# A change to a kernel

A Trainium2 kernel in raw Bass. Each change is traced through the code before it is run; then its result is given, and at the end why.

## The inputs

From the reference program:

~~~python
D_MODEL = 1024
BATCH = 1
SEQ = 128
DEPTH = 1
DEC_BATCH = 1
DEC_SEQ = 1024
PAST_LEN = 256
GRID_W = 64
CONV_W = D_MODEL // 2
DN_HEADS = 4
DK = 128
DV = 128
QK_W = DN_HEADS * DK
V_W = DN_HEADS * DV
D_MIX = CONV_W + V_W
D_FF = ((8 * D_MODEL // 3 + 127) // 128) * 128
CHUNK = 64
EPS = 1e-6
IN_COLS = 3 * CONV_W + 2 * QK_W + 2 * V_W + 4 * DN_HEADS
kernel_name = "hybrid_conv_gdn_diffusion_step"
_drawn_inputs = setup_inputs
def setup_inputs(seed: int = 0) -> dict:
    key = jax.random.key(seed)
    ks = jax.random.split(key, 24)
    nrm = lambda k, shape, s: jax.random.normal(k, shape, jnp.float32) * s
    dt = jnp.exp(jax.random.uniform(ks[10], (DEPTH, 2, DN_HEADS), jnp.float32,
                                    np.log(1e-3), np.log(1e-1)))
    return {
        "x_prompt": nrm(ks[0], (BATCH, SEQ, D_MODEL), 1.0),
        "x_sample": nrm(ks[1], (DEC_BATCH, DEC_SEQ, D_MODEL), 1.0),
        "state_deltanet": nrm(ks[2], (DEC_BATCH, DEPTH, 2, DN_HEADS, DK, DV), 0.3),
        "c": nrm(ks[3], (DEC_BATCH, D_MODEL), 1.0),
        "c_ctx": nrm(ks[4], (D_MODEL,), 1.0),
        "w_ada": nrm(ks[5], (DEPTH, D_MODEL, 6 * D_MODEL), 0.5 * D_MODEL ** -0.5),
        "b_ada": nrm(ks[6], (DEPTH, 6 * D_MODEL), 0.02),
        "norm1_w": 1.0 + nrm(ks[7], (DEPTH, D_MODEL), 0.02),
        "w_in": nrm(ks[8], (DEPTH, D_MODEL, IN_COLS), D_MODEL ** -0.5),
        "conv_a_w": nrm(ks[9], (DEPTH, 3, CONV_W), 0.5),
        "qkv_conv_w": nrm(ks[11], (DEPTH, 3, 2 * QK_W + V_W), 0.5),
        "a_log": jnp.log(jax.random.uniform(ks[12], (DEPTH, 2, DN_HEADS), jnp.float32, 1.0, 16.0)),
        "dt_bias": dt + jnp.log(-jnp.expm1(-dt)),
        "o_norm_w": 1.0 + nrm(ks[13], (DEPTH, DV), 0.02),
        "w_out": nrm(ks[14], (DEPTH, D_MIX, D_MODEL), D_MIX ** -0.5),
        "norm2_w": 1.0 + nrm(ks[15], (DEPTH, D_MODEL), 0.02),
        "w_up": nrm(ks[16], (DEPTH, D_MODEL, 2 * D_FF), D_MODEL ** -0.5),
        "ffn_conv_w": nrm(ks[17], (DEPTH, 3, 3, D_FF), 1.0 / 3.0),
        "w_down": nrm(ks[18], (DEPTH, D_FF, D_MODEL), D_FF ** -0.5),
        "final_norm_w": 1.0 + nrm(ks[19], (D_MODEL,), 0.02),
    }
def setup_inputs(seed=0):
    import zlib
    import numpy as np
    out = dict(_drawn_inputs(seed))
    spreads = {}
    factors = {'state_deltanet': 2.838, 'o_norm_w': 22.394, 'norm2_w': 8.0, 'final_norm_w': 8.153}
    for name, (base, spread) in spreads.items():
        noise = np.random.default_rng([zlib.crc32(name.encode()), seed]).standard_normal(out[name].shape)
        drawn = base * np.exp(spread * noise) if base else spread * noise
        out[name] = __import__('jax').numpy.asarray(drawn.astype(out[name].dtype))
    for name, factor in factors.items():
        out[name] = (out[name] * factor).astype(out[name].dtype)
    return out
~~~

## The kernel

This version passes the check below. Parts that the changes do not touch are left out, as marked.

~~~python
import numpy as np
import concourse.bass as bass
from concourse import mybir
from concourse.alu_op_type import AluOpType as ALU
F32 = mybir.dt.float32
F32R = mybir.dt.float32r
I32 = mybir.dt.int32
ACT = mybir.ActivationFunctionType
P = 128
D = 1024
KT = D // P
LAT, CTX = 1024, 128
T = LAT + CTX
TW = 384
NT = T // TW
# ... lines 16 to 23 left out
C_BADA, C_N1, C_N2, C_NF, C_CA, C_QK, C_ON, C_C, C_CC, C_FFN = 0, 48, 56, 64, 72, 84, 120, 121, 129, 137
# ... lines 25 to 28 left out
MATS = ["ident", "ones", "UI", "LI", "US", "LS", "CB0", "CB1", "E0", "E1", "I0", "I1", "D32", "OU", "OL"]
C_SUB = C_MAT + len(MATS) * P
Q = 32
N_CONST = C_SUB + 3 * Q
# ... lines 33 to 38 left out
GROUPS = 5
# ... lines 40 to 43 left out
U_FFN = U_OUT + N_OUT
U_TAIL = U_FFN + 1 + 12 * GROUPS
N_SPLIT = U_TAIL + 5
B_FFN = U_FFN
B_TAIL = B_FFN + 1 + 16 * GROUPS
B_NORM = 16
N_UNITS = N_ADA + N_SPLIT
def constants():
    p, f = np.meshgrid(np.arange(P), np.arange(P), indexing="ij")
    same = (p // CH) == (f // CH)
    m = {"ident": p == f, "ones": p >= 0, "UI": same & (p <= f), "LI": same & (p >= f),
# ... lines 55 to 84 left out
def build(nc, const, preds, xT, s0, wts, y_out, s_out, yc_d, g_d):
# ... lines 86 to 88 left out
    def place(name, shape, dt, off=None):
        n = 4
        for s in shape[1:]:
            n *= s
        if off is None:
            off = at[0]
            at[0] += (n + 31) // 32 * 32
        return nc.alloc_sbuf_tensor_at(name, shape, dt, offset=off)
    cst = place("cst", [P, N_CONST], F32)
    prd = place("prd", [P, 2 * len(LEVELS), Q], I32)
    mod = place("mod", [P, 48, 2], F32)
    sc1 = place("sc1", [P, KT, 2], F32)
    sc2 = place("sc2", [P, KT, 2], F32)
    scT = place("scT", [P, KT, 2], F32)
# ... lines 103 to 110 left out
    def blk(n):
        return R0 + n * BLK
    assert blk(35) < 229344
    hH = place("hH", [P, KT, T], F32R, blk(0))
    hL = place("hL", [P, KT, T], F32R, blk(8))
    X = place("X", [P, KT, T], F32, blk(16))
    QKV = place("QKV", [P, 12, T], F32, blk(16))
    sq = place("sq", [P, 2, T], F32, blk(28))
    rstd = place("rstd", [P, T], F32, blk(30))
    ub = place("ub", [P, 2, T], F32, blk(31))
    ss = place("ss", [P, T], F32, blk(15))
# ... lines 122 to 148 left out
    dl = []
# ... lines 150 to 158 left out
    for d in range(2):
# ... lines 160 to 163 left out
        for nm in ("Sa", "Sb"):
            b[nm] = tail_place(f"{nm}{d}", [P, H, P])
        b["QE"], b["Xf"], b["vb"] = b["kbg"], b["A"], b["R1"]
        for nm in ("T", "Tt", "X"):
# ... lines 168 to 170 left out
        dl.append(b)
# ... lines 172 to 174 left out
    pH = place("pH", [P, 4, T], F32R, blk(24))
    pL = place("pL", [P, 4, T], F32R, blk(28))
    GS = (ROWS + 2) * (GRID + 2)
    G = place("G", [P, GS + ZC], F32, blk(32))
    fa = place("fa", [P, 2, T], F32, blk(32) + ((GS + ZC) * 4 + 31) // 32 * 32)
    sq2 = place("sq2", [P, 2, T], F32, blk(24))
    rstd2 = place("rstd2", [P, T], F32, blk(26))
    ub2 = place("ub2", [P, 2, T], F32, blk(27))
    ss2 = place("ss2", [P, T], F32, blk(29))
# ... lines 184 to 190 stand in the diff
        return cst[:, k:k + P]
    def pred(level, upper):
        return prd[:, 2 * level + upper, :]
    def bank3(side, n):
# ... lines 195 to 206 stand in the diff
        dot[0] += 1
        o = dots[0:1, dot[0]:dot[0] + 1]
        if eng is nc.gpsimd:
            nc.gpsimd.tensor_tensor(o, biases[0:1, 0:1], biases[0:1, 0:1], ALU.add)
        else:
            nc.vector.memset(o, 0.0)
    def units(eng, lo, hi, body):
        n = (hi - lo) // 4
        if n > 1:
# ... lines 216 to 240 left out
    with nc.Block() as block:
        @block.sync
        def _(sp):
            sp.dma_start(cst[:], const).then_inc(s["cst_in"], 16)
            def load(w, w4, i):
                sp.dma_start(raw[:, w4 % RAW, :], wts[w]).then_inc(raw_in[w4 % RAW], 16)
            for w in range(RAW):
                load(w, w, 0)
            sp.dma_start(X[:, 0:4, :], xT[:, 0:4, :]).then_inc(s["x_in"], 16)
            def after_ada(w, w4, i):
                sp.wait_ge(s["ada_used"], w - RAW + 1)
                load(w, w4, i)
            def after_split(w, w4, i):
                sp.wait_ge(s["wl_ready"], w - RAW - N_ADA + 1)
                load(w, w4, i)
            units(sp, RAW, N_ADA + RAW, after_ada)
            ahead = N_ADA + U_OUT + 2 + RAW
            units(sp, N_ADA + RAW, ahead, after_split)
            for d in range(2):
                sp.wait_ge(SEM["dve", False], (TT_ - 1) * N_STEP["dve", False] + STEP["dve", "cp", d])
            sp.dma_start(og[:], g_d).then_inc(s["gt_in"], 16)
            sp.dma_start(X[:], xT).then_inc(s["x2_in"], 16)
            sp.wait_ge(SEM["dve", True], TT_ * N_STEP["dve", True])
            for d in range(2):
                sp.dma_start(s_out[:, d, :, :], dl[d]["Sa"][:]).then_inc(s[f"st_out{d}"], 16)
# ... lines 266 to 275 stand in the diff
                    scan = name.isupper()
                    if scan not in parts:
                        continue
                    t = tile if scan else (tile[0], tile[1] + 1)
                    for d in range(2):
                        def after(e, of, dd, back=0):
                            if isinstance(t[0], int) and t[1] < back:
                                return
                            n = N_STEP[e, of.isupper()]
                            eng.wait_ge(SEM[e, of.isupper()], t[0] * n + ((t[1] - back) * n + STEP[e, of, dd]))
                        stage(name, d, t, after).then_inc(SEM[me, scan], 1)
            run((0, -1), (False,))
            if ahead_of_scan:
                ahead_of_scan()
            run((0, 0), (False, True))
            with eng.Fori(1, TT_ - 2) as i:
                run((i, 0), (False, True))
            run((0, TT_ - 2), (False, True))
            if between:
                between()
            run((0, TT_ - 1), (True,))
# ... lines 297 to 303 left out
        def cols_of(t, d, lo, n):
            x = place_of(t, d)
            return slice(x * P + lo, x * P + lo + n) if isinstance(x, int) else bass.ds(x * P + lo, n)
        def at_of(x):
            return slice(x, x + 1) if isinstance(x, int) else bass.ds(x, 1)
# ... lines 309 to 321 left out
        def mask4(m):
            return mat(m).rearrange("p (b n) -> p b n", n=Q).unsqueeze(1).broadcast_to([P, H, P // Q, Q])
        def rows(k, d):
            c = k if d == 0 else 1 - k
            return c, slice(CH * c, CH * c + CH)
        GG, NG, GE, BG, BT, KE, CD0, CD1 = range(0, 32, 4)
        def delta_pool(pool):
            gp = nc.gpsimd
            def stage(name, d, t, after):
                b = dl[d]
# ... lines 332 to 336 left out
                if name == "CD":
                    after("dve", "SU1", d, 1)
                    plain(pool)
                    return gp.tensor_copy(b["cd"][:].unsqueeze(1), SC[:, at_of(place_of(t, d)), d, CD0:CD0 + 8])
                if name == "qd":
                    after("act", "eg", d)
                    after("dve", "cp", d)
                    after("pe", "O1", d, 1)
                    return gp.tensor_tensor(b["QD"][:], b["QE"][:], b["qkv"][:, 0:H, :], ALU.mult)
# ... lines 346 to 354 stand in the diff
            act.wait_ge(side_free[(N_Z - 1) % 2], (N_Z - 1) // 2 + 1)
            def stage(name, d, t, after):
                b = dl[d]
                sc = b["sc"]
                P0, P1 = 4 * d, 4 * d + 1
                if name == "eg":
                    after("pe", "gb", d)
                    after("pe", "wT", d, 1)
                    return A(b["QE"][:], heads(P0), ACT.Exp)
# ... lines 364 to 369 left out
                if name == "nc":
                    after("dve", "a", d)
                    after("pe", "y3", d, 1)
                    for q in range(0, P, Q):
                        last = A(b["X"][q:q + Q], b["A"][q:q + Q, :, q:q + Q], ACT.Copy)
# ... lines 375 to 390 left out
                if name[:2] == "xc":
                    after("pe", "x" + name[2:], d)
                    return A(b["X"][:], small(P1), ACT.Copy, scale=-1.0)
# ... lines 394 to 400 left out
            delta_run(act, "act", stage)
        def delta_dve(dve):
            V = nc.vector
            dve.wait_ge(s["prd_in"], 16)
            def stage(name, d, t, after):
                b = dl[d]
# ... lines 407 to 413 left out
                if name == "g1":
                    after("act", "eg", d)
                    after("pe", "u", d, 1)
                    return V.tensor_tensor(b["R1"][:], heads(P0), bh(mat(f"E{d}")), ALU.add)
                if name == "g2":
                    after("dve", "pt", d, 1)
                    return V.tensor_tensor(b["R2"][:], heads(P0), bh(mat(f"I{d}")), ALU.add)
# ... lines 421 to 424 left out
                    return V.tensor_tensor(b["A"][:], heads(P1), b["R1"][:], ALU.mult)
# ... lines 426 to 430 left out
                if name == "at32":
                    after("pe", "trA", d)
                    after("pe", "x3", d, 1)
                    return V.tensor_tensor(b["AT32"][:], heads(P1), bh(mat("D32")), ALU.mult)
                if name == "t0":
# ... lines 436 to 439 left out
                    return V.tensor_tensor(b["T"][:], b["X"][:], bh(cst[:, k:k + Q]), ALU.mult)
                if name == "t1":
                    after("dve", "t0", d)
                    return V.tensor_tensor(b["T"][:], b["T"][:], bh(cst[:, C_SUB:C_SUB + Q]), ALU.add)
# ... lines 444 to 485 left out
                cur, new = (b["Sa"], b["Sb"]) if k == 0 else (b["Sb"], b["Sa"])
# ... lines 487 to 506 left out
            def ahead_of_scan():
                dve.wait_ge(s["gate_out"], 16 * N_GATE)
                V.memset(oT[:], 0.0).then_inc(s["oz"], 1)
                dve.wait_ge(s["oz"], 2)
            def between():
# ... lines 512 to 514 left out
                V.memset(dl[0]["Sa"][:], 0.0)
                V.memset(dl[1]["Sa"][:], 0.0).then_inc(s["oz"], 1)
            delta_run(dve, "dve", stage, ahead_of_scan, between)
        def delta_pe(pe):
            M = nc.tensor.matmul
            def stage(name, d, t, after):
                b = dl[d]
                P0, P1, S0, S1 = range(4 * d, 4 * d + 4)
                def four(k, left, right, rows=slice(0, P)):
                    for h in range(H):
                        last = M(ps[:, k, h * P:h * P + P], left[rows, h, :],
                                 right[rows, h, :], start=True, stop=True)
                    return last
                def four_small(k, left, right):
                    for h in range(H):
                        last = M(ps[:, k, h * P:h * P + P], left[:, h, :], right.rearrange("p h n -> p (h n)"),
                                 start=True, stop=True)
                    return last
                def turn(k, x, h0=0):
                    for h in range(H):
                        last = nc.tensor.transpose(ps[:, k, h * P:h * P + P], x[:, h0 + h, :], mat("ident"))
                    return last
                q, k_ = b["qkv"][:, 0:H, :], b["qkv"][:, H:2 * H, :]
                if name == "gb":
                    after("pool", "sc", d)
                    after("act", "uc", d, 1)
                    for h in range(H):
                        last = nc.tensor.transpose(ps[:, P0, h * P:h * P + P],
                                                   b["sc"][:, GG + h:GG + h + 1].broadcast_to([P, P]), mat("ident"))
# ... lines 544 to 573 left out
                if name[0] == "y":
# ... lines 575 to 577 left out
                    return four_small(P1, b["TT"], b["X"])
# ... lines 579 to 587 left out
                cur = b["Sa"] if k == 0 else b["Sb"]
                if name[:2] == "WS":
                    after("act", "wc", d)
                    if k == 0:
                        after("dve", "SU1", d, 1)
                        if isinstance(t[0], int) and t[1] == 0:
                            pe.wait_ge(s[f"s0_in{d}"], 16)
# ... lines 595 to 608 left out
                for h in range(H):
                    last = M(ps[:, S0, h * P + c * CH:h * P + c * CH + CH], cur[:, h, :],
                             b["QD"][:, h, c * CH:c * CH + CH], start=(k == 0 and h == 0), stop=False)
                for h in range(H if k else 0):
                    last = M(ps[:, S0, h * P:h * P + P], b["vnew"][:, h, :], b["PT"][:, h, :],
                             start=False, stop=(h == H - 1))
                return last
            delta_run(pe, "pe", stage)
        @block.gpsimd
        def _(pool):
            pool.dma_start(X[:, 4:8, :], xT[:, 4:8, :]).then_inc(s["x_in1"], 16)
# ... lines 620 to 636 left out
            for g in range(N_GATE):
                w = U_GATE + g
                low(w + 2, w + 2)
                pool.wait_ge(side_free[w % 2], w // 2 + 1)
# ... lines 641 to 652 left out
            def p_low(f, slot, cnt):
                pool.wait_ge(s["pH_ready"], cnt)
                nc.gpsimd.tensor_tensor(pL[:, slot, :], fa[:, f % 2, :], pH[:, slot, :].bitcast(F32),
                                        ALU.subtract).then_inc(s["pL_ready"], 1)
# ... lines 657 to 671 left out
        def _(act):
# ... lines 673 to 675 left out
            for k, col in enumerate((C_C, C_CC)):
                last = A(scT[:, :, k], cst[:, col:col + KT], ACT.Tanh, scale=0.5)
            last.then_inc(s["act_step"], 1)
# ... lines 679 to 682 left out
                for j in range(2):
                    last = A(modrow[:, m % 2, 512 * j:512 * j + 512], ps[0:2, 4 + 2 * (m % 2) + j, :], ACT.Copy)
                last.then_inc(s["modrow_ready"], 1)
            astep = Tally(s["act_step"])
            astep.n = 1
            def square(k, b, sqb, total):
                if k == 0:
                    act.wait_ge(s["x_in"] if b < 4 else s["x_in1"], 16)
                else:
# ... lines 692 to 702 stand in the diff
                A(rs[:], rs[:], ACT.Exp, scale=-0.5).then_inc(s["rstd_ready"], 1)
            def norm_high(k, ubuf, shift):
                act.wait_ge(s["mod_ready"], 2)
                for b in range(KT):
                    act.wait_ge(s["u_ready"], 8 * k + b + 1)
                    A(hH[:, b, 0:LAT], ubuf[:, b % 2, 0:LAT], ACT.Identity, bias=mod[:, shift * 8 + b, 0:1])
                    A(hH[:, b, LAT:T], ubuf[:, b % 2, LAT:T], ACT.Identity,
                      bias=mod[:, shift * 8 + b, 1:2]).then_inc(s["hH_ready"], 1)
            for b in range(KT):
                square(0, b, sq, ss)
            ada_rows(0)
            ada_rows(1)
            norm_rstd(0, rstd, 0)
# ... lines 716 to 723 left out
            def evac_rows(side, dst_s, dst_c, row):
                per = TW // GRID
                for n in range(NT):
                    rows = min(per, ROWS - n * per)
                    A(dst_s[:, row + n * per:row + n * per + rows, 1:GRID + 1],
                      bank3(side, n)[:, 0:rows * GRID].rearrange("p (r c) -> p r c", c=GRID), ACT.Copy)
                return A(dst_c[:, 1:CTX + 1], bank3(side, NT - 1)[:, LAT - (NT - 1) * TW:TW], ACT.Copy)
# ... lines 731 to 733 left out
            def qkv_block(b, b4, i):
                act.wait_ge(s["blk_done"], b + 1)
# ... lines 736 to 738 left out
                evac_rows(b4 % 2, zs, zc, 0).then_inc(side_free[b4 % 2], 1)
# ... lines 740 to 748 left out
            def norm_qk(n):
# ... lines 750 to 752 left out
                A(qn[:], QKV[:, n, :], ACT.Square).then_inc(s["qs_ready"], 1)
                for j in range(NT):
                    act.wait_ge(s["qs_done"], NT * n + (j + 1 if j < 1 else NT))
                    A(qn[:, j * TW:j * TW + TW], ps[:, 6 + (NT * n + j) % 2, 0:TW], ACT.Ln,
                      bias=biases[:, 0:1]).then_inc(s["qs_read"], 1)
                act.wait_ge(s["qs_read"], NT * n + NT)
                A(qn[:], qn[:], ACT.Exp, scale=-0.5, bias=(biases[:, 1:2] if n < H else 0.0)).then_inc(s["qr_ready"], 1)
            b = N_QKV
            act.wait_ge(s["blk_done"], b + 1)
            high(b + 2, b + 2, 0)
            for n in range(NT):
                last = A(abT[:, n * TW:n * TW + TW], bank3(b % 2, n)[0:16], ACT.Copy)
            last.then_inc(side_free[b % 2], 1)
            for j in range(4):
                for k in range(3):
                    b = U_CONV + 3 * j + k
                    act.wait_ge(s["blk_done"], b + 1)
                    high(b + 2, b + 2, 0)
                    if k == 0:
                        if j:
                            act.wait_ge(s["yc_out1"], 16 * j)
                        for n in range(NT):
                            last = A(ccb[:, n * TW:n * TW + TW], bank3(b % 2, n), ACT.Copy)
                        last.then_inc(side_free[b % 2], 1)
                    if k == 2:
                        act.wait_ge(side_free[b % 2], b // 2 + 1)
# ... lines 779 to 784 left out
            def table_exps():
# ... lines 786 to 793 left out
                A(cst[:, C_ALOG:C_ALOG + 8], cst[:, C_ALOG:C_ALOG + 8], ACT.Exp).then_inc(s["g_act"], 1)
# ... lines 795 to 808 left out
            for g in range(N_GATE):
                b = U_GATE + g
                act.wait_ge(s["blk_done"], b + 1)
# ... lines 812 to 815 left out
                if g:
                    act.wait_ge(side_free[(b - 1) % 2], (b - 1) // 2 + 1)
                for n in range(NT):
                    last = A(tb[:, n * TW:n * TW + TW], bank3(b % 2, n), ACT.Tanh, scale=0.5)
# ... lines 820 to 826 left out
            for h in range(H):
                A(osq[:, h, :], oT[:, h, :], ACT.Square).then_inc(s["o_sq"], 1)
            for h in range(H):
                act.wait_ge(s["o_st"], h + 1)
                for n in range(NT):
                    last = A(ors[:, h, n * TW:n * TW + TW], bank3(h % 2, n), ACT.Ln, scale=1.0 / P,
                             bias=biases[:, 0:1])
                last.then_inc(s["o_ln"], 1)
            for h in range(H):
                act.wait_ge(s["o_ln"], h + 1)
                A(ors[:, h, :], ors[:, h, :], ACT.Exp, scale=-0.5).then_inc(s["o_rs"], 1)
            for h in range(H):
                act.wait_ge(s["o_m"], h + 1)
                A(hH[:, 4 + h, :], oT[:, h, :], ACT.Copy).then_inc(s["mixH"], 1)
            for b in range(U_OUT, U_FFN):
                act.wait_ge(s["blk_done"], b + 1)
                high(b + 2, b + 2, 0)
                square(1, b - U_OUT, sq2, ss2)
            norm_rstd(1, rstd2, 1)
            norm_high(1, ub2, 3)
            gs = G[:, 0:GS].rearrange("p (r c) -> p r c", c=GRID + 2)
            gc = G[:, GS:GS + ZC]
            act.wait_ge(s["ffn_init"], 1)
            def gt_block(f, side):
                if not isinstance(f, int) or f:
                    act.wait_ge(s["fc_done"], f)
                evac_rows(side, gs, gc, 1).then_inc(side_free[side], 1)
            def gelu(f, f4):
                act.wait_ge(s["fc_done"], f + 1)
                A(fa[:, f4 % 2, :], fa[:, f4 % 2, :], ACT.Gelu_apprx_tanh).then_inc(s["gelu_done"], 1)
            def p_high(f, f4, slot, side, nfree):
                act.wait_ge(side_free[side], nfree)
                A(pH[:, slot, :], fa[:, f4 % 2, :], ACT.Copy).then_inc(s["pH_ready"], 1)
            act.wait_ge(s["blk_done"], B_FFN + 1)
            high(U_FFN + 2, U_FFN + 2, 0)
            gt_block(0, B_FFN % 2)
            with act.Fori(0, GROUPS) as g:
                ub0, b0 = U_FFN + 1, B_FFN + 1
                for f in range(4):
                    act.wait_ge(s["blk_done"], g * 16 + (b0 + 2 * f + 1))
# ... lines 867 to 869 left out
                    act.wait_ge(s["blk_done"], g * 16 + (b0 + 2 * f + 2))
                    high(g * 12 + (ub0 + 2 * f + 3), ub0 + 2 * f + 3, g * 3)
                    p_high(g * 4 + f, f, f, (b0 + 2 * f + 1) % 2, g * 8 + ((b0 + 2 * f + 1) // 2 + 1))
                for j in range(4):
                    act.wait_ge(s["blk_done"], g * 16 + (b0 + 8 + 2 * j + 2))
                    high(g * 12 + (ub0 + 8 + j + 2), ub0 + 8 + j + 2, g * 3)
            f0 = 4 * GROUPS
            act.wait_ge(s["blk_done"], B_TAIL + 1)
            high(U_TAIL + 2, U_TAIL + 2, 0)
            gelu(f0, f0)
            gt_block(f0 + 1, B_TAIL % 2)
            act.wait_ge(s["blk_done"], B_TAIL + 2)
            high(U_TAIL + 3, U_TAIL + 3, 0)
            p_high(f0, f0, 0, (B_TAIL + 1) % 2, (B_TAIL + 1) // 2 + 1)
            gelu(f0 + 1, f0 + 1)
            act.wait_ge(s["blk_done"], B_TAIL + 3)
            high(U_TAIL + 4, U_TAIL + 4, 0)
            p_high(f0 + 1, f0 + 1, 1, (B_TAIL + 2) % 2, (B_TAIL + 2) // 2 + 1)
            for b in range(KT):
                square(2, b, sq3, ss3)
            norm_rstd(2, rstd3, 1)
        @block.vector
        def _(dve):
            V = nc.vector
            V.memset(biases[:, 0:1], EPS)
            V.memset(biases[:, 1:2], -0.5 * float(np.log(P)))
            V.memset(biases[:, 2:3], 1.0).then_inc(s["bias_set"], 1)
            dve.wait_ge(s["cst_in"], 16)
            V.tensor_scalar(wqk[:], cst[:, C_QK:C_QK + 36], 0.5, None, ALU.mult)
            V.tensor_scalar(onw[:], cst[:, C_ON:C_ON + 1], 0.5, None, ALU.mult).then_inc(s["oz"], 1)
            dve.wait_ge(s["act_step"], 1)
            dve.wait_ge(s["oz"], 1)
            for k, col in enumerate((C_C, C_CC)):
                last = V.scalar_tensor_tensor(scT[:, :, k], scT[:, :, k], 1.0, cst[:, col:col + KT], ALU.add, ALU.mult)
# ... lines 904 to 906 left out
            def add_bias(lo, hi, n):
                dve.wait_ge(s["modps_ready"], hi)
                V.tensor_tensor(mod[:, 8 * lo:8 * hi, :],
                                ps[:, 3, 16 * lo:16 * hi].rearrange("p (b k) -> p b k", k=2),
                                cst[:, C_BADA + 8 * lo:C_BADA + 8 * hi].unsqueeze(2).broadcast_to([P, 8 * (hi - lo), 2]),
                                ALU.add).then_inc(s["mod_ready"], 1)
                dve.wait_ge(s["mod_ready"], n)
            def scale_of(dst, row, col):
                V.scalar_tensor_tensor(dst[:], mod[:, 8 * row:8 * row + 8, :], 1.0,
                                       cst[:, col:col + 8].unsqueeze(2).broadcast_to([P, 8, 2]),
                                       ALU.add, ALU.mult).then_inc(s["mod_ready"], 1)
            def norm_apply(k, scl, ubuf, rs, shift):
                dve.wait_ge(s["rstd_ready"], k + 1)
                def u_of(b):
                    if b >= 2:
                        dve.wait_ge(s["hL_ready"], 8 * k + b - 1)
                    for which, (lo, hi) in enumerate(((0, LAT), (LAT, T))):
                        last = V.scalar_tensor_tensor(ubuf[:, b % 2, lo:hi], X[:, b, lo:hi], scl[:, b, which:which + 1],
                                                      rs[:, lo:hi], ALU.mult, ALU.mult)
                    last.then_inc(s["u_ready"], 1)
                u_of(0)
                for b in range(KT):
                    if b + 1 < KT:
                        u_of(b + 1)
                    dve.wait_ge(s["hH_ready"], 8 * k + b + 1)
                    dve.wait_ge(s["u_ready"], 8 * k + b + 1)
                    for which, (lo, hi) in enumerate(((0, LAT), (LAT, T))):
                        last = V.scalar_tensor_tensor(hL[:, b, lo:hi], ubuf[:, b % 2, lo:hi],
                                                      mod[:, shift * 8 + b, which:which + 1],
# ... lines 936 to 946 stand in the diff
            dve.wait_ge(s["mod_ready"], 2)
            norm_apply(0, sc1, ub, rstd, 0)
            add_bias(2, 6, 3)
            scale_of(sc2, 4, C_N2)
            dve.wait_ge(s["hL_ready"], 8)
            V.memset(zp[:], 0.0).then_inc(s["z_init"], 1)
            zs = zp[:, 0:ZS].rearrange("p (r c) -> p r c", c=GRID + 2)
            zc = zp[:, ZS:ZS + ZC]
            step = Tally(s["dve_step"])
# ... lines 956 to 967 left out
            def qkv_block(b, b4, chain):
                dve.wait_ge(side_free[b4 % 2], b4 // 2 + 1 if isinstance(b, int) else chain.i * 2 + b4 // 2 + 1)
# ... lines 970 to 978 left out
            chain = Tally(s["conv_step"])
# ... lines 980 to 991 left out
            for j in range(4):
# ... lines 993 to 995 left out
                dve.wait_ge(side_free[b % 2], b // 2 + 1)
                b += 1
                dve.wait_ge(s["blk_done"], b + 1)
                dve.wait_ge(s["conv_done"], N_QKV + j)
                per = TW // GRID
                for n in range(NT):
                    rows = min(per, ROWS - n * per)
                    V.tensor_tensor(zs[:, n * per:n * per + rows, 1:GRID + 1],
                                    bank3(b % 2, n)[:, 0:rows * GRID].rearrange("p (r c) -> p r c", c=GRID),
                                    ccb[:, n * TW:n * TW + rows * GRID].rearrange("p (r c) -> p r c", c=GRID), ALU.mult)
                V.tensor_tensor(zc[:, 1:CTX + 1], bank3(b % 2, NT - 1)[:, TW - CTX:TW], ccb[:, LAT:T],
                                ALU.mult).then_inc(side_free[b % 2], 1)
                dve.wait_ge(side_free[b % 2], b // 2 + 1)
                dve.wait_ge(s["qkv_done"], N_QKV)
                if j:
                    dve.wait_ge(side_free[(b - 2) % 2], (b - 2) // 2 + 1)
                norm_qk(b)
                conv3(chain, lambda t: cst[:, C_CA + 4 * t + j:C_CA + 4 * t + j + 1], s["conv_done"])
                b += 1
                dve.wait_ge(s["blk_done"], b + 1)
                dve.wait_ge(s["conv_done"], N_QKV + j + 1)
                for n in range(NT):
                    last = V.tensor_tensor(ccb[:, n * TW:n * TW + TW], bank3(b % 2, n), acc[:, n * TW:n * TW + TW],
                                           ALU.mult)
                last.then_inc(side_free[b % 2], 1)
# ... lines 1021 to 1024 left out
            def table_alpha():
                ab = ps[:, 6, 0:TT_ * 16].rearrange("p (t c) -> p t c", c=16)
                dve.wait_ge(s["g_act"], 1)
                b8 = lambda col: cst[:, col:col + 8].unsqueeze(1).broadcast_to([P, TT_, 8])
# ... lines 1029 to 1044 left out
            for g in range(N_GATE):
# ... lines 1046 to 1049 left out
                else:
                    dve.wait_ge(side_free[(b - 1) % 2], (b - 1) // 2 + 1)
                for n in range(NT):
                    last = V.scalar_tensor_tensor(acc[:, n * TW:n * TW + TW], tb[:, n * TW:n * TW + TW], 1.0,
                                                  bank3(b % 2, n), ALU.add, ALU.mult)
                last.then_inc(side_free[b % 2], 1)
# ... lines 1056 to 1062 left out
            for h in range(H):
                dve.wait_ge(s["o_rs"], h + 1)
                step.inc(V.tensor_tensor(oT[:, h, :], oT[:, h, :], ors[:, h, :], ALU.mult))
                dve.wait_ge(s["dve_step"], step.value())
                V.scalar_tensor_tensor(oT[:, h, :], oT[:, h, :], onw[:, 0:1], og[:, h, :], ALU.mult,
                                       ALU.mult).then_inc(s["o_m"], 1)
            def residual(b, side, ob, gate):
                xs = (lambda lo, hi: X[:, ob, lo:hi])
                for n in range(NT):
                    lo, hi = n * TW, min((n + 1) * TW, LAT)
                    last = V.scalar_tensor_tensor(xs(lo, hi), bank3(side, n)[:, 0:hi - lo], mod[:, gate * 8 + ob, 0:1],
                                                  xs(lo, hi), ALU.mult, ALU.add)
                last = V.scalar_tensor_tensor(xs(LAT, T), bank3(side, NT - 1)[:, TW - CTX:TW],
                                              mod[:, gate * 8 + ob, 1:2], xs(LAT, T), ALU.mult, ALU.add)
                last.then_inc(side_free[side], 1)
# ... lines 1078 to 1088 stand in the diff
            V.memset(G[:], 0.0).then_inc(s["ffn_init"], 1)
            gs = G[:, 0:GS].rearrange("p (r c) -> p r c", c=GRID + 2)
            gc = G[:, GS:GS + ZC]
            fch = Tally(s["dve_step"])
            fch.n = step.n
            def conv9(f, f4, side, nfree):
                dve.wait_ge(side_free[side], nfree)
                dst = fa[:, f4 % 2, 0:LAT].rearrange("p (r c) -> p r c", c=GRID)
                dctx = fa[:, f4 % 2, LAT:T]
                w = (lambda t: cst[:, C_FFN + FB * t + f:C_FFN + FB * t + f + 1]) if isinstance(f, int) else \
                    (lambda t: cst[:, bass.ds(f + (C_FFN + FB * t), 1)])
                first = True
                for dy in range(3):
                    for dx in range(3):
# ... lines 1103 to 1114 left out
                        else:
                            fch.inc(last)
                            dve.wait_ge(s["dve_step"], fch.value())
            def product(f, f4, side, ndone):
                dve.wait_ge(s["gelu_done"], f + 1)
                dve.wait_ge(s["blk_done"], ndone)
                for n in range(NT):
                    last = V.tensor_tensor(fa[:, f4 % 2, n * TW:n * TW + TW], fa[:, f4 % 2, n * TW:n * TW + TW],
                                           bank3(side, n), ALU.mult)
                last.then_inc(side_free[side], 1)
            conv9(0, 0, B_FFN % 2, B_FFN // 2 + 1)
            def group(g, dyn):
                b0 = B_FFN + 1
                for f in range(4):
                    fi = g * 4 + f
                    bg = b0 + 2 * f
                    if dyn or f:
                        dve.wait_ge(s["pL_ready"], g * 4 + f)
                    conv9(g * 4 + (f + 1), f + 1, bg % 2, g * 8 + (bg // 2 + 1))
                    product(fi, f, (bg + 1) % 2, g * 16 + (bg + 2))
                for ob in range(KT):
                    b = b0 + 8 + ob
                    dve.wait_ge(s["blk_done"], g * 16 + (b + 1))
                    residual(b, b % 2, ob, 5)
            group(0, False)
            with dve.Fori(1, GROUPS) as g:
                fch.enter(g - 1, 32)
                group(g, True)
                fch.leave(GROUPS - 1)
            f0 = 4 * GROUPS
            dve.wait_ge(s["pL_ready"], f0)
            conv9(f0 + 1, f0 + 1, B_TAIL % 2, B_TAIL // 2 + 1)
            product(f0, f0, (B_TAIL + 1) % 2, B_TAIL + 2)
# ... lines 1148 to 1164 stand in the diff
            M = nc.tensor.matmul
            def ada(m):
                for kt in range(KT):
                    u = 8 * m + kt
                    pe.wait_ge(raw_in[u % RAW], (u // RAW + 1) * 16)
                    for j in range(2):
                        last = M(ps[0:2, 4 + 2 * (m % 2) + j, :], scT[:, kt, :], raw[:, u % RAW, 512 * j:512 * j + 512],
                                 start=(kt == 0), stop=(kt == KT - 1))
                    last.then_inc(s["ada_used"], 1)
            def turn(m):
                pe.wait_ge(s["modrow_ready"], m + 1)
                for b in range(KT):
# ... lines 1177 to 1193 stand in the diff
                    turn(m - 1)
            turn(5)
            pe.wait_ge(s["mod_ready"], 3)
            def product_step(side, k, kts, left, right):
                rh, rl = right(k)
                for w, lo in ((wH, False), (wL, True)):
                    lhs = left(w, k)
                    for n in range(NT):
                        c = slice(n * TW, n * TW + TW)
                        last = M(bank3(side, n), lhs, rh[:, c], start=(k == 0 and not lo),
                                 stop=(lo and k == kts - 1))
                        if not lo:
                            M(bank3(side, n), lhs, rl[:, c], start=False, stop=False)
                return last
            def product_block(side, kts, left, right, ready):
                for k in range(kts):
                    ready(k)
                    last = product_step(side, k, kts, left, right)
                last.then_inc(s["blk_done"], 1)
# ... lines 1213 to 1216 left out
            def model_block(u, u4, free, ready):
                pe.wait_ge(s["wl_ready"], u + 1)
                if free[1] is not None:
                    pe.wait_ge(side_free[free[0]], free[1])
                product_block(free[0], KT, w_of(u4), h_of, ready)
            def model_pair(u, b, ready):
                for k in range(KT):
                    ready(k)
                    for o in range(2):
                        if k == 0:
                            pe.wait_ge(s["wl_ready"], u + o + 1)
                            if b + o >= 2:
                                pe.wait_ge(side_free[(b + o) % 2], (b + o) // 2)
                        last = product_step((b + o) % 2, k, KT, w_of(u + o), h_of)
                        if k == KT - 1:
                            last.then_inc(s["blk_done"], 1)
            no_wait = lambda k: None
            h1_ready = lambda k: pe.wait_ge(s["hL_ready"], k + 1)
# ... lines 1235 to 1239 left out
            def norm_qk(k, n, base):
# ... lines 1241 to 1243 left out
                m = NT * n + j
                if j == 0:
                    pe.wait_ge(s["qs_ready"], base + (n + 1))
                if n or j == 2 or not isinstance(base, int):
                    pe.wait_ge(s["qs_read"], base * NT + (m - 1))
                M(ps[:, 6 + m % 2, 0:TW], mat("ones"), qn[:, j * TW:j * TW + TW], start=True,
# ... lines 1250 to 1255 left out
            def table_turn():
                pe.wait_ge(side_free[N_QKV % 2], N_QKV // 2 + 1)
                pe.wait_ge(s["qs_read"], 2 * H * NT)
                for t in range(TT_):
                    last = M(ps[:, 6, 16 * t:16 * t + 16], abT[:, t * P:t * P + P], mat("ident")[0:16, 0:16],
                             start=True, stop=True)
                last.then_inc(s["abt_ready"], 1)
            def table_sums():
                pe.wait_ge(s["g_dve"], 4)
                for d in range(2):
                    for k, m in enumerate((("UI", "LS"), ("LI", "US"))[d]):
                        M(ps[:, 7, 72 * k:72 * k + 72].rearrange("p (t c) -> p t c", c=8)[:, :, 4 * d:4 * d + 4],
                          mat(m), la[:, :, 4 * d:4 * d + 4], start=True, stop=True)
                for k in range(2):
                    last = M(ps[:, 7, 144 + 72 * k:216 + 72 * k], mat(f"CB{k}"), la[:].rearrange("p t c -> p (t c)"),
# ... lines 1271 to 1277 left out
            for h in range(H):
# ... lines 1279 to 1281 left out
                for n in range(NT):
                    last = M(bank3(h % 2, n), mat("ones"), osq[:, h, n * TW:n * TW + TW], start=True, stop=True)
                last.then_inc(s["o_st"], 1)
            pe.wait_ge(s["o_ln"], H)
            def mix_ready(k):
                if k < 4:
                    pe.wait_ge(s[f"yH_in{k // 2}"], 16)
                    pe.wait_ge(s[f"yL_in{k // 2}"], 16)
                else:
                    pe.wait_ge(s["mixL"], k - 3)
# ... lines 1292 to 1299 stand in the diff
                return pH[:, k, :], pL[:, k, :]
            def down(u, u4, b, bdyn, fis, width, p0, first):
                left = lambda o: lambda w, k: w[:, u4 % 2, (k * width + o) * P:(k * width + o) * P + P]
                pe.wait_ge(s["wl_ready"], u + 1)
                if first:
                    pe.wait_ge(s["pL_ready"], p0 + (fis - 1))
                    for o in range(2):
                        pe.wait_ge(side_free[(b + o) % 2], bdyn + (b + o) // 2)
                        for k in range(fis - 1):
                            product_step((b + o) % 2, k, fis, left(o), p_of)
                    pe.wait_ge(s["pL_ready"], p0 + fis)
                    for o in range(2):
                        product_step((b + o) % 2, fis - 1, fis, left(o), p_of).then_inc(s["blk_done"], 1)
                for o in range(2 if first else 0, width):
                    pe.wait_ge(side_free[(b + o) % 2], bdyn + (b + o) // 2)
                    product_block((b + o) % 2, fis, left(o), p_of, no_wait)
            with pe.Fori(0, GROUPS) as g:
                for k in range(1, 8):
                    u, b = U_FFN + 1 + k, B_FFN + 1 + k
                    model_block(g * 12 + u, u, (b % 2, g * 8 + b // 2), no_wait)
                for j in range(4):
                    u, b = U_FFN + 9 + j, B_FFN + 9 + 2 * j
                    down(g * 12 + u, u, b, g * 8, 4, 2, g * 4, j == 0)
                u, b = U_FFN + 13, B_FFN + 17
                model_block(g * 12 + u, u, (b % 2, g * 8 + b // 2), no_wait)
            for k in range(1, 3):
# ... lines 1326 to 1333 stand in the diff
    from concourse.bass_utils import run_bass_kernel_spmd
    f = lambda a: np.asarray(a, dtype=np.float32)
    cols = lambda a: f(a).reshape(-1, P).T
    mats, preds, ind = constants()
    rep = lambda a: np.broadcast_to(f(a).reshape(1, -1), (P, 2 * H))
    const = np.ascontiguousarray(np.concatenate([
        cols(b_ada), cols(norm1_w), cols(norm2_w), cols(final_norm_w), cols(conv_a_w), cols(qkv_conv_w),
        cols(o_norm_w), cols(c), cols(c_ctx), cols(ffn_conv_w), rep(dt_bias), rep(a_log), ind, mats], 1))
    assert const.shape[1] == N_CONST
    tok = np.concatenate([f(x_sample)[0], f(x_prompt)[0]], 0)
    xT = np.ascontiguousarray(tok.T.reshape(KT, P, T).transpose(1, 0, 2))
    s0 = np.ascontiguousarray(f(state_deltanet)[0, 0].transpose(2, 0, 1, 3))
# ... lines 1346 to 1350 left out
    us = [wa[k * P:k * P + P, m * D:m * D + D] for m in range(6) for k in range(KT)]
    blk = lambda lo: unit(wi[:, lo:lo + P])
# ... lines 1353 to 1360 left out
    us += [unit(wo[:, b * P:b * P + P]) for b in range(KT)]
# ... lines 1362 to 1374 left out
    ins = {"const": const, "preds": preds.reshape(P, -1, Q), "xT": xT, "s0": s0, "wts": wts}
    dts = {"preds": I32}
    args = [nc.dram_tensor(k, v.shape, dts.get(k, F32), kind="ExternalInput").ap() for k, v in ins.items()]
    y = nc.dram_tensor("y", (P, KT, T), F32, kind="ExternalOutput").ap()
# ... lines 1379 to 1386 left out
~~~

## The check

Each version is built for the chip and then run in the instruction-level simulator with its race detector on. The run must end, and the outputs must be finite and agree with the reference within bounds. A version can fail by a data race, a semaphore race, a deadlock, NaN or inf, wrong values, a read of memory that it has not written, or a refusal by the build. The simulator fills memory that was never written with NaN and refuses most reads of bytes that still belong to an earlier tile.

## Change 1, to the kernel above

~~~diff
--- before.py
+++ after.py
@@ -184,7 +184,6 @@
     ss3 = place("ss3", [P, T], F32, blk(5))
     sq3 = place("sq3", [P, 2, T], F32, blk(0))
     rstd3 = place("rstd3", [P, T], F32, blk(2))
-    yb = place("yb", [P, 2, T], F32, blk(3))
     ps = nc.alloc_psum_tensor("ps", [P, 8, 512], F32)
     def mat(name):
         k = C_MAT + MATS.index(name) * P
@@ -195,12 +194,13 @@
         return ps[:, 3 * side + n, 0:TW]
     names = ("cst_in prd_in x_in x_in1 s0_in0 s0_in1 st_out0 st_out1 bias_set z_init ffn_init oz "
              "wh_ready wl_ready ada_used modrow_ready modps_ready mod_ready qs_ready qs_done qs_read qr_ready qm_done sc_ready sq_ready "
-             "sq_used st_done rstd_ready u_ready hH_ready hL_ready blk_done side_free0 side_free1 conv_step "
+             "sq_used sq_last st_done rstd_ready u_ready hH_ready hL_ready blk_done side_free0 side_free1 conv_step "
              "conv_done tanh_done qkv_done yc_out0 yc_out1 yc_high yc_low gate_out abt_ready g_act g_dve g_pe sc_tab pre_pe pre_act pre_dve "
              "pre_pool scan_pe scan_dve scan_pool x2_in yH_in0 yH_in1 yL_in0 yL_in1 gt_in o_sq o_st o_ln o_rs o_m mixH mixL fc_done gelu_done "
-             "pH_ready pL_ready y_ready y_out0 y_out1 dve_step act_step").split()
+             "pH_ready pL_ready y_ready dve_step act_step").split()
     s = {n: nc.alloc_semaphore(n) for n in names}
     raw_in = [nc.alloc_semaphore(f"raw_in{k}") for k in range(RAW)]
+    y_sent = [nc.alloc_semaphore(f"y_sent{b}") for b in range(KT)]
     side_free = [s["side_free0"], s["side_free1"]]
     dot = [0]
     def plain(eng):
@@ -266,10 +266,11 @@
             units(sp, ahead, N_UNITS, after_split)
             for b in range(KT):
                 sp.wait_ge(s["y_ready"], b + 1)
-                sp.dma_start(y_out[:, b, :], yb[:, b % 2, :]).then_inc(s[f"y_out{b % 2}"], 16)
-            for k in range(2):
-                sp.wait_ge(s[f"y_out{k}"], 16 * KT // 2)
-                sp.wait_ge(s[f"st_out{k}"], 16)
+                sp.dma_start(y_out[:, b, :], X[:, b, :]).then_inc(y_sent[b], 16)
+            for b in range(KT):
+                sp.wait_ge(y_sent[b], 16)
+            for d in range(2):
+                sp.wait_ge(s[f"st_out{d}"], 16)
         def delta_run(eng, me, stage, ahead_of_scan=None, between=None):
             def run(tile, parts):
                 for name in ORDER[me]:
@@ -346,9 +347,10 @@
                 after("act", "at", d)
                 return gp.tensor_tensor(b["AT"][:], b["AT"][:], bh(mat(("OU", "OL")[d])), ALU.mult)
             pool.wait_ge(s["sc_tab"], 1)
-            for d in range(2):
-                pool.dma_start(dl[d]["Sa"][:], s0[:, d, :, :]).then_inc(s[f"s0_in{d}"], 16)
-            delta_run(pool, "pool", stage)
+            def ahead_of_scan():
+                for d in range(2):
+                    pool.dma_start(dl[d]["Sa"][:], s0[:, d, :, :]).then_inc(s[f"s0_in{d}"], 16)
+            delta_run(pool, "pool", stage, ahead_of_scan)
         def delta_act(act):
             A = nc.scalar.activation
             act.wait_ge(s["qkv_done"], N_QKV)
@@ -692,11 +694,16 @@
                     xb = (U_OUT, B_TAIL + 3)[k - 1] + b
                     act.wait_ge(side_free[xb % 2], xb // 2 + 1)
                 if b >= 3:
-                    act.wait_ge(s["sq_used"], 7 * k + b - 2)
-                A(sqb[:, b % 2, :] if b else total[:], X[:, b, :], ACT.Square).then_inc(s["sq_ready"], 1)
+                    act.wait_ge(s["sq_used"], 6 * k + b - 2)
+                if b < KT - 1:
+                    A(sqb[:, b % 2, :] if b else total[:], X[:, b, :], ACT.Square).then_inc(s["sq_ready"], 1)
+                else:
+                    for n in range(NT):
+                        c = slice(n * TW, n * TW + TW)
+                        A(sqb[:, b % 2, c], X[:, b, c], ACT.Square).then_inc(s["sq_last"], 1)
             def norm_rstd(k, rs, side):
-                act.wait_ge(s["st_done"], k + 1)
                 for n in range(NT):
+                    act.wait_ge(s["st_done"], NT * k + n + 1)
                     last = A(rs[:, n * TW:n * TW + TW], bank3(side, n), ACT.Ln, scale=1.0 / D, bias=biases[:, 0:1])
                 astep.inc(last)
                 act.wait_ge(s["act_step"], astep.value())
@@ -936,11 +943,11 @@
                                                       hH[:, b, lo:hi].bitcast(F32), ALU.add, ALU.subtract)
                     last.then_inc(s["hL_ready"], 1)
             def add_square(k, b, sqb, total):
-                dve.wait_ge(s["sq_ready"], 8 * k + b + 1)
+                dve.wait_ge(s["sq_ready"], 7 * k + b + 1)
                 if b > 1:
-                    dve.wait_ge(s["sq_used"], 7 * k + b - 1)
+                    dve.wait_ge(s["sq_used"], 6 * k + b - 1)
                 V.tensor_tensor(total[:], total[:], sqb[:, b % 2, :], ALU.add).then_inc(s["sq_used"], 1)
-            for b in range(1, KT):
+            for b in range(1, KT - 1):
                 add_square(0, b, sq, ss)
             add_bias(0, 2, 1)
             scale_of(sc1, 1, C_N1)
@@ -1078,11 +1085,10 @@
             dve.wait_ge(s["x2_in"], 16)
             for ob in range(KT):
                 b = U_OUT + ob
+                if ob > 1:
+                    add_square(1, ob - 1, sq2, ss2)
                 dve.wait_ge(s["blk_done"], b + 1)
                 residual(b, b % 2, ob, 2)
-                if ob > 1:
-                    add_square(1, ob - 1, sq2, ss2)
-            add_square(1, KT - 1, sq2, ss2)
             dve.wait_ge(side_free[(U_FFN - 1) % 2], (U_FFN - 1) // 2 + 1)
             norm_apply(1, sc2, ub2, rstd2, 3)
             dve.wait_ge(s["hL_ready"], 16)
@@ -1148,17 +1154,14 @@
             product(f0 + 1, f0 + 1, (B_TAIL + 2) % 2, B_TAIL + 3)
             for ob in range(KT):
                 b = B_TAIL + 3 + ob
+                if ob > 1:
+                    add_square(2, ob - 1, sq3, ss3)
                 dve.wait_ge(s["blk_done"], b + 1)
                 residual(b, b % 2, ob, 5)
-                if ob > 1:
-                    add_square(2, ob - 1, sq3, ss3)
-            add_square(2, KT - 1, sq3, ss3)
             dve.wait_ge(side_free[(B_TAIL + 10) % 2], (B_TAIL + 10) // 2 + 1)
             dve.wait_ge(s["rstd_ready"], 3)
             for b in range(KT):
-                if b >= 2:
-                    dve.wait_ge(s[f"y_out{b % 2}"], 16 * (b // 2))
-                V.scalar_tensor_tensor(yb[:, b % 2, :], X[:, b, :], cst[:, C_NF + b:C_NF + b + 1], rstd3[:],
+                V.scalar_tensor_tensor(X[:, b, :], X[:, b, :], cst[:, C_NF + b:C_NF + b + 1], rstd3[:],
                                        ALU.mult, ALU.mult).then_inc(s["y_ready"], 1)
         @block.tensor
         def _(pe):
@@ -1177,17 +1180,20 @@
                     last = M(ps[:, 3, 16 * m + 2 * b:16 * m + 2 * b + 2], modrow[:, m % 2, P * b:P * b + P],
                              mat("ident")[0:2, 0:2], start=True, stop=True)
                 last.then_inc(s["modps_ready"], 1)
-            def stats(k, total, side):
-                pe.wait_ge(s["sq_used"], 7 * k + 7)
+            def stats(k, total, last_sq, side):
+                pe.wait_ge(s["sq_used"], 6 * k + 6)
                 for n in range(NT):
-                    last = M(bank3(side, n), mat("ones"), total[:, n * TW:n * TW + TW], start=True, stop=True)
-                last.then_inc(s["st_done"], 1)
+                    M(bank3(side, n), mat("ones"), total[:, n * TW:n * TW + TW], start=True, stop=False)
+                for n in range(NT):
+                    pe.wait_ge(s["sq_last"], NT * k + n + 1)
+                    M(bank3(side, n), mat("ones"), last_sq[:, n * TW:n * TW + TW], start=False,
+                      stop=True).then_inc(s["st_done"], 1)
             pe.wait_ge(s["sc_ready"], 2)
             ada(0)
             ada(1)
             turn(0)
             turn(1)
-            stats(0, ss, 0)
+            stats(0, ss, sq[:, 1, :], 0)
             for m in range(2, 6):
                 ada(m)
                 if m >= 3:
@@ -1292,8 +1298,8 @@
             model_pair(U_OUT, U_OUT, mix_ready)
             for u in range(U_OUT + 2, U_FFN):
                 model_block(u, u, (u % 2, u // 2), no_wait)
-            pe.wait_ge(side_free[1], (B_FFN - 2) // 2 + 1)
-            stats(1, ss2, 1)
+            pe.wait_ge(side_free[(B_FFN - 2) % 2], (B_FFN - 2) // 2 + 1)
+            stats(1, ss2, sq2[:, 1, :], 1)
             pe.wait_ge(s["rstd_ready"], 2)
             model_pair(U_FFN, B_FFN, lambda k: pe.wait_ge(s["hL_ready"], 9 + k))
             def p_of(k):
@@ -1326,8 +1332,8 @@
                 model_block(U_TAIL + k, U_TAIL + k, ((B_TAIL + k) % 2, (B_TAIL + k) // 2), no_wait)
             for j in range(2):
                 down(U_TAIL + 3 + j, U_TAIL + 3 + j, B_TAIL + 3 + 4 * j, 0, 2, 4, 4 * GROUPS, j == 0)
-            pe.wait_ge(side_free[1], (B_TAIL + 9) // 2 + 1)
-            stats(2, ss3, 1)
+            pe.wait_ge(side_free[(B_TAIL + 9) % 2], (B_TAIL + 9) // 2 + 1)
+            stats(2, ss3, sq3[:, 1, :], 1)
 def kernel(x_prompt, x_sample, state_deltanet, c, c_ctx, w_ada, b_ada, norm1_w, w_in, conv_a_w, qkv_conv_w,
            a_log, dt_bias, o_norm_w, w_out, norm2_w, w_up, ffn_conv_w, w_down, final_norm_w):
     import concourse.bacc as bacc
~~~

### Trace

1. The hunks in order:
 - `yb` at `blk(3)` is dropped.
 - `sq_last` is added, `y_out0` and `y_out1` go, and eight `y_sent` semaphores come.
 - The sync engine stores `X[:, b, :]` instead of `yb`, then waits on each `y_sent[b]` and both `st_out`.
 - The pool's load of `Sa` moves into `ahead_of_scan`.
 - ACT `square` writes its last block in three pieces, and `norm_rstd` waits per piece.
 - DVE `add_square` covers blocks 1 to 6, with new multipliers 7 and 6.
 - In the two residual loops `add_square` moves ahead of the `blk_done` wait.
 - The final scaling writes `X` in place.
 - PE `stats` accumulates two matmuls per bank, and its callers take the side from a parity.

2. Square counts. Per norm k, `sq_ready` rises for b=0..6, so 7 times; `sq_used` rises for b=1..6, so 6 times; `sq_last` and `st_done` rise 3 times each.
 - DVE at k=0, b=1 waits `sq_ready` 2; at k=1, b=1 it waits 9; at k=2, b=6 it waits 21, the last.
 - `add_square` at k=1, b=2 waits `sq_used` 7, the first add of that norm, so the running total is ordered.
 - The loops `range(1, KT - 1)` and `ob` = 2..7 with `ob - 1` both give b=1..6. The counts agree.

3. Does a square overwrite a slot still being added? ACT at b=3 writes slot 1 after `sq_used` 6k+1, the add of b=1. At b=4 it waits 6k+2, the add of b=2 in slot 0. At b=7 it waits 6k+5, the add of b=5 in slot 1. The add of b=6 reads slot 0. No slot is reused early.

4. Reads of the last square. PE is given `sq[:, 1, :]`, `sq2[:, 1, :]` and `sq3[:, 1, :]`; 7 % 2 = 1, so this is where ACT wrote b=7. The wait `NT * k + n + 1` is 1, 2, 3 at k=0, 4, 5, 6 at k=1 and 7, 8, 9 at k=2. ACT increments once per column piece in the same order, so piece n is written when PE reads it. The total is complete through `sq_used` 6k+6, and the b=0 write is ordered before the adds through `sq_ready`.

5. PSUM accumulation. Three matmuls with `start=True` open one group in each of the banks 3*side+0, +1, +2; then `start=False, stop=True` adds to each. Does one opening clear another's bits? The Trainium skill's PSUM page says a first matmul clears its own 2 KiB bank only, and these are three banks with identical columns. The sum is total plus the square of b=7, the old seven-term sum.

6. ACT reads bank n after `st_done` 3k+n+1, which the second matmul into bank n raises. PE may then be writing bank n+1, another bank, so there is no collision. The Ln writes go to `rstd` blk 30, `rstd2` blk 26 and `rstd3` blk 2, while PE still reads `sq` 28-29 and `ss` 15, `sq2` 24-25 and `ss2` 29, or `sq3` 0-1 and `ss3` 5. All are disjoint. Later overwriters (such as `hL` over `ss` at blk 15) follow `rstd_ready`, raised after all three `st_done` waits.

7. Side choice. Could `side_free[(B_FFN - 2) % 2]` now name side 0 while `stats(1, ..., 1)` writes side 1? Twelve QKV blocks, one decay block, twelve conv blocks and four gate blocks give `U_OUT` = 29 (the constant lines are left out, but `b = N_QKV` for `abT` and the column split fit this). With `N_OUT` = 8, `U_FFN` = 37. The value 35 % 2 is 1 and the count is 35 // 2 + 1 = 18, exactly the old wait. Block 36 sits on side 0, so residual 7 may read banks 0-2 while PE writes 3-5. For the tail, `B_TAIL` = 37 + 1 + 80 = 118, and 127 % 2 = 1 with count 64, again the old wait. Were 37 wrong and even, the old expression would not have needed B_FFN - 2; the old form also fits odd. The question closes.

8. At k=0, `stats` writes banks 0-2. `ada` uses 4-7 and `turn` uses 3, so no neighbour shares them. After k=1, the next `model_pair` follows `rstd_ready` 2, so ACT has left banks 3-5.

9. Deadlock from the moved add. At `ob` = 2 DVE waits for the square of b=1, which needs `side_free` of block 30 at 16: residual 1, already issued. ACT sits behind `high(b + 2)` and `blk_done` of that same earlier block, neither needing residual 2. At `ob` = 7 the square of b=6 needs residual 6, done one trip before. PE in `stats(1)` needs `sq_used` 12 from that trip and `sq_last` from the square after residual 7; block 36 was issued before `stats`, so residual 7 proceeds. The tail has the same chain: `sq_used` 18, then `sq_last` 7. At k=0 the squares depend only on X loads and adds. Every waiter waits on something earlier.

10. In-place output. DVE writes `X[:, b, :]` after `rstd_ready` 3. That follows all ACT squares of X, each of which followed its residual through `side_free`. The remaining wait on `side_free` of block 128 (65) orders the last residual on DVE itself. The operation reads and writes identical addresses; the Trainium skill's VectorE page puts the split-halves hazard on single-source two-port modes, and this has two tensor inputs. The store of block b waits `y_ready` b+1, and DVE never writes that block again, so dropping the back-pressure waits loses nothing. Each store has its own semaphore, and the sync engine waits 16 on all eight.

11. State load. Pool now runs `run((0, -1), (False,))`, then issues both loads of `Sa`. Could its pre-scan stages wait on something needing `s0_in`? At that point t[1] = 0, so `after("pe", "O1", d, 1)` returns at once; the others named are lower-case. PE waits `s0_in` 16 in `WS` with k == 0 and t[1] == 0 before reading `Sa`; the DVE state update at k=0 comes after PE's result. The load is issued later than before, so any earlier occupant of those bytes is at least as well ordered. DVE's memset of `Sa` in `between` falls after the latent tiles.

12. Semaphores: names change by -2 +1, and eight are added, a net growth of 7 against the 256 on the core, of which some are reserved; the total cannot be formed from the printed lines. Matmul operands are fp32 SBUF into PSUM with 384 columns, legal.

13. The riskiest new access is the early `stats(1)` write to banks 3-5 while DVE handles the last block; it closes with `side_free[(B_FFN - 2) % 2]` at 18, which is side 1. No trace led to a fault, so the forecast is a pass, with the left-out constants as the remaining doubt.

Verdict before the run: it passes the check (chance of passing: 88 in 100).

### Result

The version passed the check.

## Why change 1 passed

A near version failed with a data race:

~~~text
PsumBankConflict: PSUM bank conflict (core 0): DVE READ(ps) and the earlier PE WRITE(ps) both use PSUM bank 0, partitions 0-31, and nothing orders them: the earlier instruction is PE instruction #4666 and engine DVE is only synchronized with PE instructions through #4665.
Prior Instruction I-8152 :  PE Matmult wait:S[sq_used]>=12 out=[dt.float32@ps_set:[[4096, 128], [1, 384]]] in=[dt.float32@ss2_138_set:[[1152, 128], [1, 384]], dt.float32@cst_49_set+481:[[2369, 128], [1, 128]]] start_tensor_calc=True stop_tensor_calc=False tile_size=(128, 128) tile_position=(0, 0) 
[cut]
~~~

From that version to this one:

~~~diff
--- before.py
+++ after.py
@@ -850,5 +850,5 @@
                 high(b + 2, b + 2, 0)
                 square(1, b - U_OUT, sq2, ss2)
-            norm_rstd(1, rstd2, 0)
+            norm_rstd(1, rstd2, 1)
             norm_high(1, ub2, 3)
             gs = G[:, 0:GS].rearrange("p (r c) -> p r c", c=GRID + 2)
@@ -895,5 +895,5 @@
             for b in range(KT):
                 square(2, b, sq3, ss3)
-            norm_rstd(2, rstd3, 0)
+            norm_rstd(2, rstd3, 1)
         @block.vector
         def _(dve):
@@ -1300,5 +1300,5 @@
                 model_block(u, u, (u % 2, u // 2), no_wait)
             pe.wait_ge(side_free[(B_FFN - 2) % 2], (B_FFN - 2) // 2 + 1)
-            stats(1, ss2, sq2[:, 1, :], 0)
+            stats(1, ss2, sq2[:, 1, :], 1)
             pe.wait_ge(s["rstd_ready"], 2)
             model_pair(U_FFN, B_FFN, lambda k: pe.wait_ge(s["hL_ready"], 9 + k))
@@ -1334,5 +1334,5 @@
                 down(U_TAIL + 3 + j, U_TAIL + 3 + j, B_TAIL + 3 + 4 * j, 0, 2, 4, 4 * GROUPS, j == 0)
             pe.wait_ge(side_free[(B_TAIL + 9) % 2], (B_TAIL + 9) // 2 + 1)
-            stats(2, ss3, sq3[:, 1, :], 0)
+            stats(2, ss3, sq3[:, 1, :], 1)
 def kernel(x_prompt, x_sample, state_deltanet, c, c_ctx, w_ada, b_ada, norm1_w, w_in, conv_a_w, qkv_conv_w,
            a_log, dt_bias, o_norm_w, w_out, norm2_w, w_up, ffn_conv_w, w_down, final_norm_w):
~~~

The easiest place to break was the second norm's `stats`. DVE now issues `add_square(1, ob - 1, sq2, ss2)` before `residual(b, b % 2, ob, 2)`. At `ob` = 7 that raises `sq_used` to 12, so PE may start the total's matmuls while DVE still reads block `U_FFN` - 1.

`pe.wait_ge(side_free[(B_FFN - 2) % 2], (B_FFN - 2) // 2 + 1)` covers only the block before it. `stats(1, ss2, sq2[:, 1, :], 1)` keeps PE off the last block's side: it writes banks 3 to 5 while the last residual reads banks 0 to 2.

The near version passed side 0, and `norm_rstd(1, rstd2, 0)` read there too. Its message names a PE matmul waiting `S[sq_used]>=12`, reading `ss2`, with start true and stop false: the first loop of `stats(1, ...)`, writing bank 0. The DVE read is likely the last residual. DVE is synchronized only through PE #4665, and the writer is #4666.

The rule comes from the message and from the Trainium skill's PSUM page: two engines on one bank and quadrant need ordering. The page adds that different banks are safe. The kernel before the change also used side 1, and there `sq_used` reached its full count only after the last residual had issued on DVE.

On a chip. No chip run of this version is shown, and a pass in the simulator leaves that open.

The trace in hindsight. The forecast was right. Step 7 decided it: the wait covers side 1, block 36 lies on side 0, and `stats(1)` writes banks 3-5. Step 13 named the same access as riskiest.

Two statements are false. Step 1 says that the callers of `stats` "take the side from a parity": only the `side_free` index in the waits before the second and third calls does, while the side passed to `stats` is still a literal, 0 for the first norm and 1 for the others. Step 5 says "the old seven-term sum". Blocks 0 to 7 give eight squares: seven in the total and the square of b=7.

Step 7 rested on left-out constants and on a guess about what the old expression "would not have needed". The near version's bank-0 conflict supports an odd `U_FFN`, since the last residual then reads side 0, and the pass settles the doubt in the simulator. Step 11 also rested partly on left-out stages; the pass settles the new place of the state load there.

To carry over. When an accumulation's last add is moved ahead of the final PSUM read on the same engine, recheck which bank side the waiting matmul writes, and whether its own wait covers that read or only an earlier block's.
